# Full hybrid mLSTM and chunk-attention block: streamed fp16 hi/lo GEMMs, an overlapped adaLN/RMSNorm prologue, interleaved head generators and a fused output tail

A Trainium2 kernel in Tile, reviewed for correctness before it was run.

## The reference

~~~python
import jax, jax.numpy as jnp
from jax import lax
import numpy as np
D_MODEL = 2048
BATCH = 1
SEQ = 512
DEPTH = 1
CHUNK = 64
M_HEADS = 4
M_HEAD_DIM = 256
M_WIDTH = M_HEADS * M_HEAD_DIM
CONV_WIDTH = 4
FORGET_BIAS_LO = 3.0
FORGET_BIAS_HI = 6.0
A_HEADS = 8
A_HEAD_DIM = 128
A_WIDTH = A_HEADS * A_HEAD_DIM
LEFT_CHUNKS = 8
BAND = (LEFT_CHUNKS + 1) * CHUNK
MAX_REL = 128
N_REL = MAX_REL + CHUNK
N_BRANCH = 2
IN_COLS = 5 * M_WIDTH + 2 * M_HEADS + 4 * A_WIDTH + N_BRANCH * D_MODEL
EPS = 1e-6
kernel_name = "hybrid_mlstm_chunkattn_gated_block"
def rmsnorm(x, g):
    xf = x.astype(jnp.float32)
    y = xf * lax.rsqrt(jnp.mean(xf * xf, axis=-1, keepdims=True) + EPS)
    return (y * g).astype(x.dtype)
def to_heads(t, n_heads):
    b, s, _ = t.shape
    return t.reshape(b, s, n_heads, -1).transpose(0, 2, 1, 3)
def from_heads(t):
    b, h, s, dh = t.shape
    return t.transpose(0, 2, 1, 3).reshape(b, s, h * dh)
def split_columns(proj):
    sizes = [M_WIDTH] * 5 + [M_HEADS] * 2 + [A_WIDTH] * 4 + [D_MODEL] * N_BRANCH
    idx = [int(v) for v in np.cumsum(sizes)[:-1]]
    return jnp.split(proj, idx, axis=-1)
def causal_depthwise_conv(u, w, b):
    s = u.shape[1]
    up = jnp.pad(u, ((0, 0), (CONV_WIDTH - 1, 0), (0, 0)))
    out = b
    for tap in range(CONV_WIDTH):
        out = out + up[:, tap:tap + s] * w[tap]
    return out
def mlstm_cell(q, k, v, ig, lf):
    b_, h_, s_, dh = q.shape
    nc = s_ // CHUNK
    def chunks(t):
        return jnp.moveaxis(t.reshape(b_, h_, nc, CHUNK, *t.shape[3:]), 2, 0)
    tril = jnp.tril(jnp.ones((CHUNK, CHUNK), dtype=bool))
    def step(carry, inp):
        C, n, m = carry
        qc, kc, vc, ic, fc = inp
        bcum = jnp.cumsum(fc, axis=-1)
        d = jnp.where(tril, bcum[..., :, None] - bcum[..., None, :] + ic[..., None, :], -jnp.inf)
        inter = bcum + m[..., None]
        m_comb = jnp.maximum(jnp.max(d, axis=-1), inter)
        w_intra = jnp.exp(d - m_comb[..., None])
        w_inter = jnp.exp(inter - m_comb)
        s = jnp.einsum('bhtd,bhsd->bhts', qc, kc) * w_intra
        num = (jnp.einsum('bhts,bhsd->bhtd', s, vc)
               + w_inter[..., None] * jnp.einsum('bhvk,bhtk->bhtv', C, qc))
        den = jnp.sum(s, axis=-1) + w_inter * jnp.einsum('bhk,bhtk->bht', n, qc)
        h = num / jnp.maximum(jnp.abs(den), jnp.exp(-m_comb))[..., None]
        b_last = bcum[..., -1]
        g = b_last[..., None] - bcum + ic
        m_new = jnp.maximum(b_last + m, jnp.max(g, axis=-1))
        w_k = jnp.exp(g - m_new[..., None])
        w_c = jnp.exp(b_last + m - m_new)
        C_new = w_c[..., None, None] * C + jnp.einsum('bhs,bhsv,bhsk->bhvk', w_k, vc, kc)
        n_new = w_c[..., None] * n + jnp.einsum('bhs,bhsk->bhk', w_k, kc)
        return (C_new, n_new, m_new), h
    init = (jnp.zeros((b_, h_, dh, dh), jnp.float32),
            jnp.zeros((b_, h_, dh), jnp.float32),
            jnp.zeros((b_, h_), jnp.float32))
    _, hs = lax.scan(step, init, (chunks(q), chunks(k), chunks(v), chunks(ig), chunks(lf)))
    return jnp.moveaxis(hs, 0, 2).reshape(b_, h_, s_, dh)
def mlstm_branch(mq, mk, mv, mo, mz, mi, mf, b_if, conv_w, conv_b, mh_norm_g):
    dt = mv.dtype
    qk = jax.nn.silu(causal_depthwise_conv(jnp.concatenate([mq, mk], axis=-1), conv_w, conv_b))
    q_in, k_in = jnp.split(qk, 2, axis=-1)
    q = to_heads(q_in, M_HEADS).astype(jnp.float32)
    k = to_heads(k_in, M_HEADS).astype(jnp.float32) * (M_HEAD_DIM ** -0.5)
    v = to_heads(mv, M_HEADS).astype(jnp.float32)
    ig = (mi + b_if[:M_HEADS]).astype(jnp.float32).transpose(0, 2, 1)
    lf = jax.nn.log_sigmoid((mf + b_if[M_HEADS:]).astype(jnp.float32)).transpose(0, 2, 1)
    h = mlstm_cell(q, k, v, ig, lf)
    h = h * lax.rsqrt(jnp.mean(h * h, axis=-1, keepdims=True) + EPS)
    h = from_heads(h) * mh_norm_g
    h = h * jax.nn.sigmoid(mo.astype(jnp.float32))
    return (h * jax.nn.silu(mz.astype(jnp.float32))).astype(dt)
def chunk_attention_branch(aq, ak, av, az, rel_bias):
    b_, s_, _ = aq.shape
    nc = s_ // CHUNK
    q = to_heads(aq, A_HEADS) * (A_HEAD_DIM ** -0.5)
    k = to_heads(ak, A_HEADS)
    v = to_heads(av, A_HEADS)
    pad = ((0, 0), (0, 0), (LEFT_CHUNKS * CHUNK, 0), (0, 0))
    k_pad = jnp.pad(k, pad)
    v_pad = jnp.pad(v, pad)
    qi = jnp.arange(CHUNK)[:, None]
    kj = jnp.arange(BAND)[None, :]
    rel = jnp.clip(qi + LEFT_CHUNKS * CHUNK - kj, -(CHUNK - 1), MAX_REL) + (CHUNK - 1)
    bias = rel_bias[:, rel].astype(jnp.float32)
    def attend(j):
        qj = lax.dynamic_slice_in_dim(q, j * CHUNK, CHUNK, axis=2)
        kb = lax.dynamic_slice_in_dim(k_pad, j * CHUNK, BAND, axis=2)
        vb = lax.dynamic_slice_in_dim(v_pad, j * CHUNK, BAND, axis=2)
        valid = ((j - LEFT_CHUNKS) * CHUNK + jnp.arange(BAND)) >= 0
        s = jnp.einsum('bhqd,bhkd->bhqk', qj, kb).astype(jnp.float32) + bias
        s = jnp.where(valid, s, -jnp.inf)
        p = jax.nn.softmax(s, axis=-1)
        return jnp.einsum('bhqk,bhkd->bhqd', p.astype(vb.dtype), vb)
    out = lax.map(attend, jnp.arange(nc))
    out = out.transpose(1, 2, 0, 3, 4).reshape(b_, A_HEADS, s_, A_HEAD_DIM)
    return from_heads(out) * jax.nn.silu(az)
def hybrid_layer(x, c, w_ada, b_ada, norm_g, w_in, b_if, conv_w, conv_b, mh_norm_g,
                 rel_bias, w_proj_m, w_proj_a, w_out):
    mod = jax.nn.silu(c) @ w_ada + b_ada
    shift, scale, gate = jnp.split(mod, 3, axis=-1)
    h = rmsnorm(x, norm_g) * (1.0 + scale[:, None]) + shift[:, None]
    proj = h @ w_in
    (mq, mk, mv, mo, mz, mi, mf, aq, ak, av, az, g_m, g_a) = split_columns(proj)
    y_m = mlstm_branch(mq, mk, mv, mo, mz, mi, mf, b_if, conv_w, conv_b, mh_norm_g)
    y_a = chunk_attention_branch(aq, ak, av, az, rel_bias)
    merged = jax.nn.sigmoid(g_m) * (y_m @ w_proj_m) + jax.nn.sigmoid(g_a) * (y_a @ w_proj_a)
    return x + gate[:, None] * (merged @ w_out)
def setup_inputs(seed: int = 0) -> dict:
    key = jax.random.key(seed)
    ks = jax.random.split(key, 16)
    f32 = jnp.float32
    nrm = lambda k, shape: jax.random.normal(k, shape, f32)
    forget_b = jnp.linspace(FORGET_BIAS_LO, FORGET_BIAS_HI, M_HEADS).astype(f32)
    b_if = jnp.concatenate([0.1 * nrm(ks[6], (DEPTH, M_HEADS)),
                            forget_b[None] + 0.1 * nrm(ks[7], (DEPTH, M_HEADS))], axis=-1)
    return {
        "x": nrm(ks[0], (BATCH, SEQ, D_MODEL)),
        "c": nrm(ks[1], (BATCH, D_MODEL)),
        "w_ada": 0.5 * D_MODEL ** -0.5 * nrm(ks[2], (DEPTH, D_MODEL, 3 * D_MODEL)),
        "b_ada": 0.02 * nrm(ks[3], (DEPTH, 3 * D_MODEL)),
        "norm_g": 1.0 + 0.02 * nrm(ks[4], (DEPTH, D_MODEL)),
        "w_in": D_MODEL ** -0.5 * nrm(ks[5], (DEPTH, D_MODEL, IN_COLS)),
        "b_if": b_if,
        "conv_w": CONV_WIDTH ** -0.5 * nrm(ks[8], (DEPTH, CONV_WIDTH, 2 * M_WIDTH)),
        "conv_b": 0.02 * nrm(ks[9], (DEPTH, 2 * M_WIDTH)),
        "mh_norm_g": 1.0 + 0.02 * nrm(ks[10], (DEPTH, M_WIDTH)),
        "rel_bias": 0.1 * nrm(ks[11], (DEPTH, A_HEADS, N_REL)),
        "w_proj_m": M_WIDTH ** -0.5 * nrm(ks[12], (DEPTH, M_WIDTH, D_MODEL)),
        "w_proj_a": A_WIDTH ** -0.5 * nrm(ks[13], (DEPTH, A_WIDTH, D_MODEL)),
        "w_out": D_MODEL ** -0.5 * nrm(ks[14], (DEPTH, D_MODEL, D_MODEL)),
        "final_norm_g": 1.0 + 0.02 * nrm(ks[15], (D_MODEL,)),
    }
def reference(x, c, w_ada, b_ada, norm_g, w_in, b_if, conv_w, conv_b, mh_norm_g,
              rel_bias, w_proj_m, w_proj_a, w_out, final_norm_g):
    for layer in range(DEPTH):
        x = hybrid_layer(x, c, w_ada[layer], b_ada[layer], norm_g[layer], w_in[layer],
                         b_if[layer], conv_w[layer], conv_b[layer], mh_norm_g[layer],
                         rel_bias[layer], w_proj_m[layer], w_proj_a[layer], w_out[layer])
    return rmsnorm(x, final_norm_g)
_drawn_inputs = setup_inputs
def setup_inputs(seed=0):
    import zlib
    import numpy as np
    out = dict(_drawn_inputs(seed))
    spreads = {}
    factors = {'b_ada': 8.0,
     'norm_g': 8.0,
     'conv_w': 3.78,
     'conv_b': 8.0,
     'mh_norm_g': 8.0,
     'rel_bias': 8.0,
     'final_norm_g': 2.747}
    for name, (base, spread) in spreads.items():
        noise = np.random.default_rng([zlib.crc32(name.encode()), seed]).standard_normal(out[name].shape)
        drawn = base * np.exp(spread * noise) if base else spread * noise
        out[name] = __import__('jax').numpy.asarray(drawn.astype(out[name].dtype))
    for name, factor in factors.items():
        out[name] = (out[name] * factor).astype(out[name].dtype)
    return out
~~~

## The kernel

A first version; none has passed the check yet.

The kernel computes the whole gated block on one core. It keeps tokens on the free axis and runs the large GEMMs as three fp16 passes over power-of-two-scaled hi/lo splits, to hold near-fp32 accuracy. The adaLN matvec, RMSNorm, modulation and the first seven projection tiles are pipelined by groups of `k` in a hand-ordered prologue. The remaining weights stream through a DMA, square, scale and split pipeline, while generators interleave attention, mLSTM and the gate matvec between GEMMs.

~~~python
from contextlib import ExitStack
import numpy as np
import concourse.bass as bass
import concourse.tile as tile
from concourse import mybir
from concourse._compat import with_exitstack
F32 = mybir.dt.float32
F16 = mybir.dt.float16
BF16 = mybir.dt.bfloat16
I32 = mybir.dt.int32
U32 = mybir.dt.uint32
AF = mybir.ActivationFunctionType
ALU = mybir.AluOpType
AX = mybir.AxisListType
PSUM = bass.MemoryType.PSUM
P = 128
D = 2048
S = 512
KT = D // P
NT = S // P
M_H, M_DH, M_W = 4, 256, 1024
A_H, A_DH, A_W = 8, 128, 1024
CONV = 4
EPS = 1e-6
NEG = -1.0e30
OFF_MQ, OFF_MK, OFF_MV, OFF_MO, OFF_MZ = 0, 1024, 2048, 3072, 4096
OFF_GATE = 5120
OFF_AQ = 5128
OFF_AK, OFF_AV, OFF_AZ = OFF_AQ + 1024, OFF_AQ + 2048, OFF_AQ + 3072
OFF_GM = OFF_AQ + 4096
OFF_GA = OFF_GM + D
PRE = [("q", 0), ("k", 0), ("z", 0), ("q", 1), ("k", 1), ("z", 1), ("q", 2)]
NPRE = len(PRE)
A_OFF = {"q": OFF_AQ, "k": OFF_AK, "v": OFF_AV, "z": OFF_AZ}
M_OFF = {"mq": OFF_MQ, "mk": OFF_MK, "mv": OFF_MV, "mo": OFF_MO, "mz": OFF_MZ}
ATT = [("k", 2), ("q", 3), ("v", 0), ("z", 2), ("k", 3), ("v", 2), ("z", 3), ("q", 4), ("k", 4), ("z", 4),
       ("v", 4), ("q", 5), ("k", 5), ("z", 5), ("if", 0), ("q", 6), ("k", 6), ("z", 6), ("v", 6),
       ("q", 7), ("k", 7), ("z", 7)]
def plan():
    u = []
    for kind, h in ATT:
        u += [(kind, h, 0), (kind, h, 1)] if kind == "v" else [(kind, h, 0)]
    for h in range(M_H):
        for kind in ("mq", "mk", "mv", "mo", "mz"):
            u += [(kind, h, 0), (kind, h, 1)]
    for d in range(0, KT, 2):
        u += [("ga", d, 0), ("ga", d + 1, 0), ("pa", d, 0), ("gm", d, 0), ("gm", d + 1, 0), ("pm", d, 0)]
    for b in range(8):
        u += [("out", b, 0), ("out", b, 1)]
    return u
PAIRS = ("v", "mv", "out")
VC = M_DH + 2
N_WARM = 16
@with_exitstack
def block_kernel(ctx: ExitStack, tc: tile.TileContext, A, out):
    nc = tc.nc
    V, ACT, PE = nc.vector, nc.scalar, nc.tensor
    const = ctx.enter_context(tc.tile_pool(name="const", bufs=1))
    big = ctx.enter_context(tc.tile_pool(name="big", bufs=1))
    stage = ctx.enter_context(tc.tile_pool(name="stage", bufs=6))
    wp = ctx.enter_context(tc.tile_pool(name="wp", bufs=5))
    tp = ctx.enter_context(tc.tile_pool(name="tp", bufs=5))
    small = ctx.enter_context(tc.tile_pool(name="small", bufs=4))
    paux = ctx.enter_context(tc.tile_pool(name="paux", bufs=1, space=PSUM))
    pmm = ctx.enter_context(tc.tile_pool(name="pmm", bufs=3, space=PSUM))
    pa = ctx.enter_context(tc.tile_pool(name="pa", bufs=4, space=PSUM))
    def load_const(name, shape, pool=None):
        t = (pool or const).tile(shape, F32, name=name)
        nc.sync.dma_start(t, A[name])
        return t
    def tmp(name):
        return tp.tile([P, S + 4], F32, tag="t", name=name)
    def bank(name):
        return pa.tile([P, S], F32, tag="pa", name=name)
    def mm_bank(name):
        return pmm.tile([P, S], F32, tag="mm", name=name)
    hsp = big.tile([P, 2, KT, S], F16, tag="A", name="hsp")
    B = big.tile([P, KT + 1, S], F32, tag="B", name="B")
    xT = B[:, 0:KT, :]
    cT = load_const("cT", [P, KT])
    b_ada = load_const("b_ada", [P, 48])
    norm_g = load_const("norm_g", [P, KT])
    onesb = const.tile([P, P], BF16, name="onesb")
    V.memset(onesb, 1.0)
    junk = const.tile([P, 2048], BF16, name="junk")
    V.memset(junk[:, 0:S], 0.0)
    ones = const.tile([P, P], F32, name="ones")
    V.memset(ones, 1.0)
    mean = const.tile([P, P], F32, name="mean")
    V.memset(mean, 1.0 / D)
    eps = const.tile([P, 1], F32, name="eps")
    V.memset(eps, EPS)
    def times(a, col, imm, name, n=1):
        t = small.tile([P, n], F32, tag=f"tm{n}", name=f"tm_{name}", bufs=16)
        if col is None:
            V.tensor_scalar(t, a, imm, None, ALU.mult)
        else:
            V.tensor_scalar(t, a, col, imm, ALU.mult, ALU.mult)
        return t
    def tot_of(cols, name, tot=None):
        if tot is None:
            tot = paux.tile([P, 512], F32, tag="aux", name=f"tot_{name}")
        for m, c in enumerate(cols):
            PE.matmul(tot[:, 0:1], lhsT=ones if c.dtype == F32 else onesb, rhs=c, start=(m == 0), stop=(m == len(cols) - 1))
        return tot
    def scale_of(tot, name, pool=None):
        pool = pool or small
        u = small.tile([P, 1], U32, tag="u", name=f"u_{name}")
        V.tensor_scalar(u, tot[:, 0:1].bitcast(U32), 24, None, ALU.logical_shift_right)
        kw = {} if pool is const else {"bufs": 12}
        sc = pool.tile([P, 1], F32, name=f"sc_{name}", **({} if pool is const else dict(tag="sc", **kw)))
        V.tensor_scalar(sc.bitcast(I32), u, -8388608.0, 204.0 * 8388608.0, ALU.mult, ALU.add)
        inv = pool.tile([P, 1], F32, name=f"inv_{name}", **({} if pool is const else dict(tag="inv", **kw)))
        V.tensor_scalar(inv.bitcast(I32), u, 8388608.0, 50.0 * 8388608.0, ALU.mult, ALU.add)
        return sc, inv
    def split(hi, lo, src, s_):
        ACT.activation(hi, src, AF.Copy, scale=s_)
        V.scalar_tensor_tensor(lo, src, s_, hi, ALU.mult, ALU.subtract)
    units = plan()
    NU = len(units)
    lead = [0] * NU
    for i, (kind, _, part) in enumerate(units):
        lead[i] = i - 1 if kind in PAIRS and part == 1 else i
    size = [KT * 8 if kind == "if" else 2048 for kind, _, _ in units]
    st, ssq, tots, scs, W = {}, {}, {}, {}, {}
    at = dict(dma=0, sq=0, tot=0, sc=0, sp=0)
    def pair_end(n):
        n = min(n, NU)
        return n + 1 if n < NU and lead[n] != n else n
    def do_dma(n):
        while at["dma"] < min(n, NU):
            i = at["dma"]
            st[i] = stage.tile([P, 2048], F32, tag="stage", name=f"st_{i}")
            nc.sync.dma_start(st[i][:, 0:size[i]], A["w_if"] if units[i][0] == "if" else A["w_u"][wu_index(i)])
            at["dma"] += 1
    def wu_index(i):
        return i - 1 if i > UIF else i
    UIF = units.index(("if", 0, 0))
    def do_squares(n):
        n = pair_end(n)
        do_dma(n)
        while at["sq"] < n:
            i = at["sq"]
            ssq[i] = small.tile([P, 1], BF16, tag="ssq", name=f"ssq_{i}", bufs=8)
            with nc.allow_low_precision(reason="only the exponent of the sum is used"):
                ACT.activation(junk[:, 0:size[i]], st[i][:, 0:size[i]], AF.Square, accum_out=ssq[i])
            at["sq"] += 1
    def do_tots():
        while at["tot"] < at["sq"]:
            i = at["tot"]
            n = 2 if i + 1 < NU and lead[i + 1] == i else 1
            do_scales()
            tots[i] = tot_of([ssq[i + m] for m in range(n)], f"w{i}")
            at["tot"] += n
    def do_scales():
        while at["sc"] < at["tot"]:
            i = at["sc"]
            scs[i] = scale_of(tots[i], f"w{i}")
            at["sc"] += 1
            if i + 1 < NU and lead[i + 1] == i:
                scs[i + 1] = scs[i]
                at["sc"] += 1
    def do_split(n):
        while at["sp"] < min(n, at["sc"]):
            i = at["sp"]
            w = wp.tile([P, 2, 2048], F16, tag="w", name=f"w_{i}")
            c = slice(0, size[i])
            split(w[:, 0, c], w[:, 1, c], st[i][:, c], scs[i][0])
            W[i] = w
            at["sp"] += 1
    att_pool = tc.tile_pool(name="att", bufs=1)
    att = att_pool.__enter__()
    sb, fac = {}, {("z", 0): 0.5, ("z", 1): 0.5}
    def qkz_tile(kind, name):
        return att.tile([P, S], F32, tag=kind, name=name, bufs=2 if kind == "k" else 3)
    sc_c = const.tile([P, KT], F32, name="silu_c")
    th_c = small.tile([P, KT], F32, tag="thc", name="th_c", bufs=1)
    ACT.activation(th_c, cT, AF.Tanh, scale=0.5)
    V.scalar_tensor_tensor(sc_c, th_c, 1.0, cT, ALU.add, ALU.mult)
    V.tensor_scalar(sc_c, sc_c, 0.5, None, ALU.mult)
    wpre, ac = {}, {}
    groups = [(0,), (1,)] + [(k, k + 1) for k in range(2, KT - 2, 2)] + [(KT - 2,), (KT - 1,)]
    single = [g[0] for g in groups if len(g) == 1]
    n_pieces = [4 if len(g) == 2 or g[0] == KT - 1 else 2 for g in groups]
    adas = {g: [] for g in range(len(groups))}
    def ada_load(g, n=4):
        ks = groups[g]
        cols = 256 * len(ks)
        nj = KT // n_pieces[g]
        for m in range(len(adas[g]), min(len(adas[g]) + n, n_pieces[g])):
            t = stage.tile([P, 2048], F32, tag="stage", name=f"ada_{g}_{m}")
            o = m * nj * cols
            src = A["w_ada2"][ks[0] // 2 - 1] if len(ks) == 2 else A["w_ada1"][single.index(ks[0])]
            nc.sync.dma_start(t[:, 0:nj * cols], src[:, o:o + nj * cols])
            adas[g].append((t, m * nj, nj, cols))
    def wpre_load(k):
        w = wp.tile([P, 2, 2048], F16, tag="w", name=f"wpre_{k}").bitcast(F32).rearrange("p a b -> p (a b)")
        n = NPRE * P
        if k == 0:
            nc.sync.dma_start(w[:, 0:n], A["w_pre"][0][:, 0:n])
        else:
            nc.sync.dma_start(w[:, 0:2 * n], A["w_pre"][k // 2])
        wpre[k] = wpre[k + 1] = w
    def matvec(t, a, j0, nj, cols):
        for n in range(nj):
            j = j0 + n
            d, w = a[j % 2], t[:, n * cols:(n + 1) * cols]
            if j < 2:
                V.tensor_scalar(d, w, sc_c[:, j:j + 1], None, ALU.mult)
            else:
                V.scalar_tensor_tensor(d, w, sc_c[:, j:j + 1], d, ALU.mult, ALU.add)
            if j == KT - 1:
                V.tensor_tensor(a[0], a[0], a[1], ALU.add)
    def matvec_sum(a, cols, name, pm=None):
        if pm is None:
            pm = paux.tile([P, 512], F32, tag="aux", name=f"pm_{name}")
        for v in range(cols // P):
            PE.matmul(pm[:, v:v + 1], lhsT=a[:, v * P:(v + 1) * P], rhs=ones[:, 0:1], start=True, stop=True)
        return pm
    def acc(g, m0, m1):
        for t, j0, nj, cols in adas[g][m0:m1]:
            if j0 == 0:
                ac[g] = [qkz_tile(x, f"ac_{g}_{x}")[:, 0:cols] for x in "qz"]
            matvec(t, ac[g], j0, nj, cols)
    modc = const.tile([P, KT, 2], F32, name="modc")
    ssq_h = const.tile([P, KT], F32, name="ssq_h")
    def mod(g):
        ks = groups[g]
        c = slice(ks[0], ks[-1] + 1)
        pm = matvec_sum(ac[g][0], 256 * len(ks), f"ada{g}")
        V.tensor_tensor(modc[:, c, :], pm[:, 0:2 * len(ks)].rearrange("p (k e) -> p k e", e=2),
                        b_ada[:, 2 * ks[0]:2 * ks[0] + 2 * len(ks)].rearrange("p (k e) -> p k e", e=2), ALU.add)
        for k in ks:
            V.scalar_tensor_tensor(modc[:, k, 0:1], modc[:, k, 0:1], 1.0, norm_g[:, k:k + 1], ALU.add, ALU.mult)
            ACT.activation(xT[:, k, :], xT[:, k, :], AF.Identity, scale=modc[:, k, 0:1], bias=modc[:, k, 1:2])
            ACT.activation(junk[:, 0:S], xT[:, k, :], AF.Square, accum_out=ssq_h[:, k:k + 1])
    def xhat(k0, k1):
        for k in range(k0, min(k1, KT)):
            V.tensor_tensor(xT[:, k, :], xT[:, k, :], rstd, ALU.mult)
    ada_load(0)
    for k in range(0, KT, 2):
        nc.sync.dma_start(xT[:, k:k + 2, :], A["xT"][:, k:k + 2, :])
    wpre_load(0)
    ada_load(1)
    nc.sync.dma_start(wpre[0][:, NPRE * P:2 * NPRE * P], A["w_pre"][0][:, NPRE * P:2 * NPRE * P])
    ada_load(2, 1)
    wpre_load(2)
    ada_load(2, 1)
    ET = mybir.EngineType
    with tc.manual_schedule(engines={ET.PE, ET.DVE, ET.Activation}):
        warm = mm_bank("warm")
        for m in range(N_WARM):
            PE.matmul(warm, lhsT=onesb, rhs=junk[:, 0:S], start=True, stop=True)
        pss = bank("pss")
        acc(0, 0, 1)
        sq = {}
        for k in range(KT):
            sq[k] = tmp(f"sq_{k}")[:, 0:S]
            ACT.activation(sq[k], xT[:, k, :], AF.Square)
            if k == 1:
                acc(0, 1, 2)
            if k < 6:
                PE.matmul(pss, lhsT=mean, rhs=sq[k], start=(k == 0), stop=False)
            elif k % 2:
                V.tensor_tensor(sq[k], sq[k - 1], sq[k], ALU.add)
                PE.matmul(pss, lhsT=mean, rhs=sq[k], start=False, stop=(k == KT - 1))
        rstd = tmp("rstd")[:, 0:S]
        ACT.activation(rstd, pss, AF.Sqrt, bias=eps); V.reciprocal(rstd, rstd)
        xhat(0, 1)
        mod(0)
        xhat(1, 4)
    accs = [mm_bank(f"pre_{i}") if i < 3 else bank(f"pre_{i}") for i in range(NPRE)]
    def tiles(k, i0, i1):
        for i in range(i0, i1):
            o = (k % 2) * NPRE * P + i * P
            PE.matmul(accs[i], lhsT=wpre[k][:, o:o + P], rhs=xT[:, k, :], start=(k == 0), stop=(k == KT - 1))
    last = len(groups) - 1
    with tc.manual_schedule(engines={ET.PE, ET.DVE, ET.Activation}):
        for g, ks in enumerate(groups[:-1]):
            if g + 1 == last:
                do_dma(1)
            ada_load(g + 1)
            if g + 2 < last:
                ada_load(g + 2, 2)
                if groups[g + 2][0] % 2 == 0:
                    wpre_load(groups[g + 2][0])
            acc(g + 1, 0, n_pieces[g + 1])
            xhat(groups[g + 1][-1] + 1, groups[min(g + 2, last)][-1] + 1)
            if g + 1 == last:
                do_squares(1)
            for k in ks[:-1]:
                tiles(k, 0, NPRE)
            tiles(ks[-1], 0, 4)
            if g + 1 == last:
                do_tots()
                do_scales()
                do_split(1)
            mod(g + 1)
            tiles(ks[-1], 4, NPRE)
        do_dma(3)
        ident = load_const("ident", [P, P])
        tri = load_const("tri", [P, P], att)
        low = load_const("low", [P, P], att)
        sel = load_const("sel", [M_H, M_H, P], att)
        mask4 = load_const("mask4", [P, P], att)
        conv_w = load_const("conv_w", [P, KT, CONV])
        conv_b = load_const("conv_b", [P, KT])
        mh_g = load_const("mh_g", [P, M_W // P])
        bif = load_const("bif", [P, NT, 8])
    do_dma(6)
    k = KT - 1
    tiles(k, 0, 2)
    hs = const.tile([P, 1], F32, name="hs")
    V.tensor_reduce(hs, ssq_h, AX.X, ALU.add)
    tot_h = tot_of([hs], "h")
    s_h, i_h = scale_of(tot_h, "h", const)
    do_squares(2)
    tiles(k, 2, 6)
    do_tots()
    tiles(k, 6, NPRE)
    do_scales()
    def pre_out(i):
        kind, h = PRE[i]
        t = qkz_tile(kind, f"{kind}{h}")
        if kind == "q":
            V.tensor_scalar(t, accs[i], A_DH ** -0.5, None, ALU.mult)
        elif kind == "k":
            ACT.activation(t, accs[i], AF.Copy)
        else:
            th = tmp(f"th_z{h}")[:, 0:S]
            ACT.activation(th, accs[i], AF.Tanh, scale=0.5)
            V.scalar_tensor_tensor(t, th, 1.0, accs[i], ALU.add, ALU.mult)
        sb[kind, h] = t
    def split_h(k0, k1):
        for k in range(k0, k1):
            if k < 13:
                split(hsp[:, 0, k, :], hsp[:, 1, k, :], xT[:, k, :], s_h)
            else:
                nc.gpsimd.tensor_scalar(xT[:, k, :], xT[:, k, :], s_h, None, ALU.mult)
                ACT.activation(hsp[:, 0, k, :], xT[:, k, :], AF.Copy)
                nc.gpsimd.tensor_tensor(hsp[:, 1, k, :], xT[:, k, :], hsp[:, 0, k, :], ALU.subtract)
    pre_out(0)
    split_h(0, KT)
    h_hi, h_lo = hsp[:, 0], hsp[:, 1]
    def feat_mm(ps, w, xhi, xlo, nk, o=0, half=None):
        for k in range(nk):
            if half and k == nk // 2:
                half()
            hi, lo = w[:, 0, o + k * P:o + (k + 1) * P], w[:, 1, o + k * P:o + (k + 1) * P]
            PE.matmul(ps, lhsT=hi, rhs=xhi(k), start=(k == 0), stop=False)
            PE.matmul(ps, lhsT=hi, rhs=xlo(k), start=False, stop=False)
            PE.matmul(ps, lhsT=lo, rhs=xhi(k), start=False, stop=(k == nk - 1))
    def tok_step(ps, t, ws, x, k):
        w, c = ws[k // 8], slice((k % 8) * 256, (k % 8 + 1) * 256)
        ts = slice(t * P, (t + 1) * P)
        PE.matmul(ps, lhsT=x[:, 0, k, ts], rhs=w[:, 0, c], start=(k == 0), stop=False)
        PE.matmul(ps, lhsT=x[:, 0, k, ts], rhs=w[:, 1, c], start=False, stop=False)
        PE.matmul(ps, lhsT=x[:, 1, k, ts], rhs=w[:, 0, c], start=False, stop=(k == KT - 1))
    def tok_mm(ps, t, ws, x):
        for k in range(KT):
            tok_step(ps, t, ws, x, k)
    def xh(k):
        return h_hi[:, k, :]
    def xl(k):
        return h_lo[:, k, :]
    def yhi(o):
        return lambda k: B[:, o + k + 1, :].bitcast(F16)[:, 0:S]
    def ylo(o):
        return lambda k: B[:, o + k + 1, :].bitcast(F16)[:, S:2 * S]
    ssq_y = const.tile([P, 2, 8], F32, name="ssq_y")
    ssq_m = const.tile([P, KT], F32, name="ssq_m")
    gatec = const.tile([P, KT], F32, name="gatec")
    y_sc = {}
    lf = const.tile([P, NT, M_H], F32, name="lf")
    ig = const.tile([P, NT, M_H], F32, name="ig")
    gts = const.tile([P, NT, 8], F32, name="gts")
    ccol = const.tile([P, 10, M_H], F32, name="ccol")
    emc = const.tile([P, NT, M_H], F32, name="emc")
    P_, A_ = "P", "A"
    OFF = [0, 4, 7, 9]
    def attention():
        ROW = [0, 1, 3, 6]
        bias = {}
        def load_bias(h):
            if h < A_H:
                bias[h] = att.tile([P, S], F32, tag="bias", name=f"bias_{h}")
                nc.sync.dma_start(bias[h], A["bias"][h])
        load_bias(0)
        for h in range(A_H):
            if h == 6:
                yield from decays()
                yield P_
            while not (("q", h) in sb and ("k", h) in sb):
                yield P_
            q, k = sb["q", h], sb["k", h]
            ps = []
            for i in range(NT):
                n = (i + 1) * P
                p = bank(f"s_{h}_{i}")
                PE.matmul(p[:, 0:n], lhsT=q[:, i * P:(i + 1) * P], rhs=k[:, 0:n], start=True, stop=True)
                ps.append(p)
            yield A_
            s = att.tile([P, 10, P], F32, tag="wt", name=f"s_{h}")
            for i in range(NT):
                n = (i + 1) * P
                si = s[:, ROW[i]:ROW[i] + i + 1, :].rearrange("p a b -> p (a b)")
                V.tensor_tensor(si, ps[i][:, 0:n], bias[h][:, S - n:S], ALU.add)
                mx = small.tile([P, 1], F32, tag="mx", name=f"mx_{h}_{i}")
                V.tensor_reduce(mx, si, AX.X, ALU.max, negate=True)
                sm = small.tile([P, 1], F32, tag="sm", name=f"sm_{h}_{i}")
                ACT.activation(si, si, AF.Exp, bias=mx, accum_out=sm)
                V.reciprocal(sm, sm)
                V.tensor_scalar(si, si, sm, None, ALU.mult)
            load_bias(h + 1)
            yield P_
            pt = []
            for j in range(NT):
                p = pa.tile([P, NT, P], F32, tag="pa", name=f"pt_{h}_{j}")
                for i in range(j, NT):
                    PE.transpose(p[:, i - j, :], s[:, ROW[i] + j, :], ident)
                pt.append(p)
            yield A_
            pT = B[:, 4:7, :].rearrange("p a (b c) -> p (a b) c", c=P)
            for j in range(NT):
                d = pT[:, OFF[j]:OFF[j] + NT - j, :]
                if j % 2 == 0:
                    ACT.copy(d, pt[j][:, 0:NT - j, :])
                else:
                    V.tensor_copy(d, pt[j][:, 0:NT - j, :])
            yield P_
            while not (("v", h // 2) in sb and ("z", h) in sb):
                yield P_
            v, z = sb["v", h // 2], sb["z", h]
            vs = slice((h % 2) * A_DH, (h % 2 + 1) * A_DH)
            po = bank(f"o_{h}")
            for j in range(NT):
                PE.matmul(po[:, j * P:S], lhsT=v[:, j, vs], rhs=pT[:, OFF[j]:OFF[j] + NT - j, :],
                          start=(j == 0), stop=(j == NT - 1))
            yield A_
            y = B[:, 8 + h, :]
            V.scalar_tensor_tensor(y, po, fac["z", h], z, ALU.mult, ALU.mult)
            ACT.activation(junk[:, 0:S], y, AF.Square, accum_out=ssq_y[:, 1, h:h + 1])
            yield P_
    mz = {}
    pairs = [(j, i) for i in range(NT) for j in range(i)]
    acr = att.tile([M_H, S], F32, name="acr")
    def decays():
        while "if" not in sb:
            yield P_
        yield A_
        V.tensor_copy(ig, gts[:, :, 0:4])
        f = gts[:, :, 4:8]
        ab = small.tile([P, NT, M_H], F32, tag="ab", name="ab", bufs=1)
        ACT.activation(ab, f, AF.Abs)
        ACT.activation(ab, ab, AF.Exp, scale=-1.0)
        ACT.activation(ab, ab, AF.Ln, bias=1.0)
        V.scalar_tensor_tensor(lf, f, 0.0, ab, ALU.min, ALU.subtract)
        yield P_
        prs = []
        for name, src, rhs in (("lfr", lf, ident), ("igr", ig, ident), ("acr", lf, tri)):
            pr = bank(f"p_{name}")
            for t in range(NT):
                PE.matmul(pr[0:4, t * P:(t + 1) * P], lhsT=src[:, t, :], rhs=rhs, start=True, stop=True)
            prs.append(pr)
        pc = bank("p_cols")
        pcv = pc[:, 0:40].rearrange("p (n h) -> p n h", h=4)
        for n, (j, i) in enumerate(pairs):
            PE.matmul(pcv[:, n, :], lhsT=low, rhs=lf[:, j, :], start=True, stop=(i == j + 1))
            for m in range(j + 1, i):
                PE.matmul(pcv[:, n, :], lhsT=ones, rhs=lf[:, m, :], start=False, stop=(m == i - 1))
        for j in range(NT):
            PE.matmul(pcv[:, 6 + j, :], lhsT=tri, rhs=lf[:, j, :], start=True, stop=True)
        yield A_
        lfr, igr, mrow = (tmp(n)[0:M_H, 0:S] for n in ("lfr", "igr", "mrow"))
        for r, pr in zip((lfr, igr, acr), prs):
            V.tensor_copy(r, pr[0:4, :])
        V.tensor_tensor_scan(mrow, lfr, igr, 0.0, ALU.add, ALU.max)
        V.tensor_tensor(acr, acr, mrow, ALU.subtract)
        for n, (j, i) in enumerate(pairs):
            V.tensor_tensor(ccol[:, n, :], pcv[:, n, :], ig[:, j, :], ALU.add)
        V.tensor_tensor(ccol[:, 6:10, :], ig, pcv[:, 6:10, :], ALU.subtract)
        yield P_
        pm = bank("p_m")
        for i in range(NT):
            PE.transpose(pm[:, i * M_H:(i + 1) * M_H], mrow[:, i * P:(i + 1) * P], ident[0:M_H, 0:M_H])
        yield A_
        ACT.activation(emc, pm[:, 0:NT * M_H].rearrange("p (i h) -> p i h", h=M_H), AF.Exp, scale=-1.0)
    def mlstm():
        for h in range(M_H):
            yield P_
            pr = bank(f"pr{h}")
            PE.matmul(pr, lhsT=sel[:, h, :], rhs=acr, start=True, stop=True)
            yield A_
            wt = att.tile([P, 10, P], F32, tag="wt", name=f"wt{h}")
            dm = tmp(f"dm{h}")[:, 0:S].rearrange("p (i s) -> p i s", s=P)
            V.tensor_tensor(dm, pr.rearrange("p (i s) -> p i s", s=P), mask4[:, None, :].to_broadcast([P, NT, P]),
                            ALU.min)
            for n, (j, i) in enumerate(pairs):
                ACT.activation(wt[:, OFF[j] + i - j, :], pr[:, i * P:(i + 1) * P], AF.Exp,
                               bias=ccol[:, n, h:h + 1])
            for i in range(NT):
                ACT.activation(wt[:, OFF[i], :], dm[:, i, :], AF.Exp, bias=ccol[:, 6 + i, h:h + 1])
            while not (("mk", h, 1) in sb):
                yield A_
            yield P_
            kq = []
            for j in range(NT):
                n = (NT - j) * P
                ps = bank(f"kq{h}_{j}")
                for dt in range(2):
                    PE.matmul(ps[:, 0:n], lhsT=sb["mk", h, dt][:, j * P:(j + 1) * P], rhs=sb["mq", h, dt][:, j * P:S],
                              start=(dt == 0), stop=(dt == 1))
                kq.append(ps)
            yield A_
            for j in range(NT):
                n = (NT - j) * P
                sl = slice(OFF[j], OFF[j] + NT - j)
                V.scalar_tensor_tensor(wt[:, sl, :], kq[j][:, 0:n].rearrange("p (t s) -> p t s", s=P),
                                       1.0 / 64.0, wt[:, sl, :], ALU.mult, ALU.mult)
            while not (("mv", h) in sb):
                yield A_
            yield P_
            v = sb["mv", h]
            pn = [bank(f"pn{h}_{i}") for i in range(NT)]
            for i in range(NT):
                for j in range(i + 1):
                    PE.matmul(pn[i][:, 0:VC], lhsT=wt[:, OFF[j] + i - j, :], rhs=v[j // 2][:, j % 2, :],
                              start=(j == 0), stop=(j == i))
            yield A_
            dn = [small.tile([P, NT], F32, tag=f"dn{e}", name=f"dn{h}_{e}", bufs=2) for e in range(4)]
            for i in range(NT):
                V.tensor_copy(dn[0][:, i:i + 1], pn[i][:, M_DH:M_DH + 1])
            V.scalar_tensor_tensor(dn[1], dn[0], -1.0, emc[:, :, h], ALU.mult, ALU.max)
            V.tensor_tensor(dn[1], dn[1], dn[0], ALU.max)
            V.reciprocal(dn[1], dn[1])
            for i in range(NT):
                ACT.activation(junk[:, 0:M_DH], pn[i][:, 0:M_DH], AF.Square, scale=dn[1][:, i:i + 1],
                               accum_out=dn[2][:, i:i + 1])
            ACT.activation(dn[3], dn[2], AF.Sqrt, scale=1.0 / M_DH, bias=eps)
            V.reciprocal(dn[3], dn[3])
            V.tensor_tensor(dn[3], dn[3], dn[1], ALU.mult)
            hn = [tmp(f"hn{h}_{e}")[:, 0:S].rearrange("p (a b) -> p a b", b=M_DH) for e in range(2)]
            for i in range(NT):
                V.tensor_scalar(hn[i // 2][:, i % 2, :], pn[i][:, 0:M_DH], dn[3][:, i:i + 1], None, ALU.mult)
            yield P_
            ph = []
            for dt in range(2):
                p = bank(f"ph{h}_{dt}")
                for i in range(NT):
                    PE.transpose(p[:, i * P:(i + 1) * P], hn[i // 2][:, i % 2, dt * P:(dt + 1) * P], ident)
                ph.append(p)
            yield A_
            for dt in range(2):
                ACT.activation(B[:, 2 * h + dt, :], ph[dt], AF.Copy, scale=mh_g[:, 2 * h + dt:2 * h + dt + 1])
            mz[h] = True
            while not (("mz", h) in sb):
                yield A_
    def split_y(b):
        yield P_
        tot = None
        ys = small.tile([P, 1], F32, tag="ys", name=f"ys{b}", bufs=2)
        yield A_
        V.tensor_reduce(ys, ssq_y[:, b, :], AX.X, ALU.add)
        yield P_
        tot = tot_of([ys], f"y{b}", (bank if b == 0 else mm_bank)(f"tot_y{b}"))
        yield A_
        y_sc[b] = scale_of(tot, f"y{b}", const)
        for n, k in enumerate(range(7, -1, -1)):
            o = 8 * b + k
            split(yhi(o)(0), ylo(o)(0), B[:, o, :], y_sc[b][0])
            if n % 4 == 3:
                yield A_
        y_sc[b, "done"] = True
    def gates_of_w_ada():
        for g in range(4):
            a = None
            for j in range(0, KT, 4):
                t = stage.tile([P, 2048], F32, tag="stage", name=f"gst_{g}_{j}")
                nc.sync.dma_start(t, A["w_adag"][g][:, j * 512:(j + 4) * 512])
                yield A_
                yield A_
                if j == 0:
                    a = tmp(f"gac_{g}_0")[:, 0:S], tmp(f"gac_{g}_1")[:, 0:S]
                matvec(t, a, j, 4, 512)
            yield P_
            pm = matvec_sum(a[0], 512, f"g{g}", bank(f"pm_g{g}"))
            yield A_
            V.tensor_tensor(gatec[:, 4 * g:4 * g + 4], pm[:, 0:4], b_ada[:, 32 + 4 * g:36 + 4 * g], ALU.add)
    PSB = {}
    th_g = {}
    mt = {}
    gw = {}
    def gemm(i):
        kind, h, part = units[i]
        w = W[i]
        if kind in ("q", "k", "z", "mq", "mk", "mo", "mz", "ga", "gm"):
            PSB[i] = mm_bank(f"ps_{i}")
            feat_mm(PSB[i], w, xh, xl, KT, half=do_tots if i == 0 else None)
        elif kind in ("v", "mv"):
            ws = (W[lead[i]], W[lead[i] + 1])
            PSB[i] = mm_bank(f"ps_{i}")
            for n in range(2):
                tok_mm(PSB[i][:, n * 256:(n + 1) * 256], 2 * part + n, ws, hsp)
        elif kind == "if":
            PSB[i] = mm_bank(f"ps_{i}")
            for t in range(NT):
                for k in range(KT):
                    ps, ts = PSB[i][:, t * 8:(t + 1) * 8], slice(t * P, (t + 1) * P)
                    hi, lo = w[:, 0, k * 8:(k + 1) * 8], w[:, 1, k * 8:(k + 1) * 8]
                    PE.matmul(ps, lhsT=h_hi[:, k, ts], rhs=hi, start=(k == 0), stop=False)
                    PE.matmul(ps, lhsT=h_hi[:, k, ts], rhs=lo, start=False, stop=False)
                    PE.matmul(ps, lhsT=h_lo[:, k, ts], rhs=hi, start=False, stop=(k == KT - 1))
        elif kind in ("pa", "pm"):
            o = 8 if kind == "pa" else 0
            PSB[i] = [mm_bank(f"ps_{i}_{n}") for n in range(2)]
            for n in range(2):
                feat_mm(PSB[i][n], w, yhi(o), ylo(o), 8, o=n * 1024)
    def evac(i):
        kind, h, part = units[i]
        ps, inv = PSB.pop(i), scs[i][1]
        if kind in "qkz":
            t = qkz_tile(kind, f"{kind}{h}")
            if kind == "q":
                iwh = times(inv, i_h, 1.0, f"u{i}")
                V.tensor_scalar(t, ps, iwh, A_DH ** -0.5, ALU.mult, ALU.mult)
            elif kind == "k":
                iwh = times(inv, i_h, 1.0, f"u{i}")
                ACT.activation(t, ps, AF.Copy, scale=iwh)
            else:
                fac["z", h] = times(inv, i_h, 0.5, f"u{i}")
                th = tmp(f"th_z{h}")[:, 0:S]
                ACT.activation(th, ps, AF.Tanh, scale=fac["z", h])
                V.scalar_tensor_tensor(t, th, 1.0, ps, ALU.add, ALU.mult)
            sb[kind, h] = t
        elif kind == "v":
            iwh = times(inv, i_h, 1.0, f"u{i}")
            v = B[:, h % 4:h % 4 + 2, :].rearrange("p a (b c) -> p (a b) c", c=256)
            ACT.activation(B[:, h % 4 + part, :], ps, AF.Copy, scale=iwh)
            if part == 1:
                sb["v", h // 2] = v
        elif kind == "if":
            iwh = times(inv, i_h, 1.0, f"u{i}")
            V.scalar_tensor_tensor(gts, ps[:, 0:32].rearrange("p (t g) -> p t g", g=8), iwh, bif, ALU.mult, ALU.add)
            sb["if"] = True
        elif kind in ("mq", "mk"):
            iwh = times(inv, i_h, 1.0, f"u{i}")
            f_ = (0 if kind == "mq" else 8) + 2 * h + part
            u = tmp(f"u_{i}")
            V.memset(u[:, 0:3], 0.0)
            ACT.activation(u[:, 3:3 + S], ps, AF.Copy, scale=iwh)
            a = tmp(f"a_{i}")[:, 0:S]
            V.tensor_scalar(a, u[:, 0:S], conv_w[:, f_, 0:1], conv_b[:, f_:f_ + 1], ALU.mult, ALU.add)
            for tap in range(1, CONV):
                V.scalar_tensor_tensor(a, u[:, tap:tap + S], conv_w[:, f_, tap:tap + 1], a, ALU.mult, ALU.add)
            th = tmp(f"th_{i}")[:, 0:S]
            ACT.activation(th, a, AF.Tanh, scale=0.5)
            t = qkz_tile(kind[1], f"{kind}{h}_{part}")
            V.scalar_tensor_tensor(t, th, 1.0, a, ALU.add, ALU.mult)
            sb[kind, h, part] = t
        elif kind == "mv":
            iwh = times(inv, i_h, 1.0, f"u{i}")
            v = att.tile([P, 2, VC], F32, tag="qz"[part], name=f"mv{h}_{part}", bufs=3)
            nc.gpsimd.memset(v[:, :, M_DH:VC], 1.0)
            ACT.activation(v[:, :, 0:M_DH], ps.rearrange("p (a b) -> p a b", b=M_DH), AF.Copy, scale=iwh)
            mt["v", part] = v
            if part == 1:
                sb["mv", h] = mt["v", 0], mt["v", 1]
        elif kind == "mo":
            hz = times(inv, i_h, 0.5, f"u{i}")
            gw[part] = qkz_tile("z", f"mo{h}_{part}")
            ACT.activation(gw[part], ps, AF.Tanh, scale=hz)
        elif kind == "mz":
            hz = times(inv, i_h, 0.5, f"u{i}")
            th = tmp(f"th_{i}")[:, 0:S]
            ACT.activation(th, ps, AF.Tanh, scale=hz)
            V.scalar_tensor_tensor(th, th, 1.0, ps, ALU.add, ALU.mult)
            V.scalar_tensor_tensor(gw[part], gw[part], 1.0, th, ALU.add, ALU.mult)
            assert mz[h]
            y = B[:, 2 * h + part, :]
            V.scalar_tensor_tensor(y, y, times(hz, None, 0.5, f"gc{i}"), gw[part], ALU.mult, ALU.mult)
            if part == 1:
                sb["mz", h] = True
            ACT.activation(junk[:, 0:S], y, AF.Square, accum_out=ssq_y[:, 0, 2 * h + part:2 * h + part + 1])
        elif kind in ("ga", "gm"):
            t = tmp(f"thg_{i}")[:, 0:S]
            ACT.activation(t, ps, AF.Tanh, scale=times(inv, i_h, 0.5, f"u{i}"))
            th_g[kind, h] = t
        elif kind in ("pa", "pm"):
            b = 1 if kind == "pa" else 0
            cm = times(inv, y_sc[b][1], 0.5, f"u{i}")
            for n in range(2):
                t = th_g.pop(("g" + kind[1], h + n))
                V.scalar_tensor_tensor(t, t, 1.0, ps[n], ALU.add, ALU.mult)
                m = mt["m"][:, h + n, :]
                if b == 1:
                    V.tensor_scalar(m, t, cm, None, ALU.mult)
                else:
                    V.scalar_tensor_tensor(m, t, cm, m, ALU.mult, ALU.add)
                    ACT.activation(junk[:, 0:S], m, AF.Square, accum_out=ssq_m[:, h + n:h + n + 1])
    side = []
    def advance(phase):
        for e in list(side):
            if e[1] == phase:
                try:
                    e[1] = next(e[0])
                except StopIteration:
                    side.remove(e)
    def add(gen):
        side.append([gen, next(gen)])
    def heads():
        yield from attention()
        add_y = split_y(1)
        side.append([add_y, next(add_y)])
        yield from mlstm()
    FIRST_G = units.index(("ga", 0, 0))
    FIRST_O = units.index(("out", 0, 0))
    m_pool = None
    side.append([heads(), P_])
    for i in range(1, NPRE):
        pre_out(i)
    for i in range(FIRST_O):
        if i == FIRST_G + 1:
            att_pool.__exit__(None, None, None)
            m_pool = tc.tile_pool(name="mp", bufs=1)
            mt["m"] = m_pool.__enter__().tile([P, KT, S], F32, name="m32")
            add(split_y(0))
        if i == FIRST_G + 4:
            add(gates_of_w_ada())
        gemm(i)
        do_scales()
        if i > 0:
            evac(i - 1)
        advance(A_)
        do_dma(i + 6)
        if i == 0:
            do_split(2)
        do_squares(i + 5)
        do_split(i + 4)
        do_tots()
        advance(P_)
    assert not side, side
    evac(FIRST_O - 1)
    ms = const.tile([P, 1], F32, name="ms")
    V.tensor_reduce(ms, ssq_m, AX.X, ALU.add)
    do_scales()
    fb = B[:, 0:8, :].rearrange("p (a b) c -> p a (b c)", a=2)
    for g in range(4):
        pg = mm_bank(f"pgate{g}")
        for n in range(4):
            dg = tmp(f"dg{g}_{n}")[:, 0:P]
            V.tensor_scalar(dg, ident, gatec[:, 4 * g + n:4 * g + n + 1], None, ALU.mult)
            PE.matmul(pg[:, n * P:(n + 1) * P], lhsT=ones, rhs=dg, start=True, stop=True)
        V.tensor_copy(fb[:, 0, g * S:(g + 1) * S], pg)
    nc.sync.dma_start(fb[:, 1, :], A["fng"].partition_broadcast(P))
    tot_m = tot_of([ms], "m")
    s_m, i_m = scale_of(tot_m, "m", const)
    msp = big.tile([P, 2, KT, S], F16, tag="A", name="msp")
    for k in range(KT):
        split(msp[:, 0, k, :], msp[:, 1, k, :], mt["m"][:, k, :], s_m)
    m_pool.__exit__(None, None, None)
    fin = ctx.enter_context(tc.tile_pool(name="fin", bufs=1))
    xo = fin.tile([P, NT, D], F32, name="xo")
    for b in range(8):
        c = slice(b * 256, (b + 1) * 256)
        for t in range(NT):
            nc.sync.dma_start(xo[:, t, c], A["x"][t][:, c])
    ssq_o = const.tile([P, NT, 8], F32, name="ssq_o")
    iwm = {}
    def out_evac(t, b, ps):
        if b not in iwm:
            iwm[b] = times(scs[FIRST_O + 2 * b][1], i_m, 1.0, f"o{b}")
        c = slice(b * 256, (b + 1) * 256)
        tt = tmp(f"tt{t}_{b}")[:, 0:256]
        V.scalar_tensor_tensor(tt, ps[:, 0:256], iwm[b], fb[:, 0, c], ALU.mult, ALU.mult)
        V.tensor_tensor(xo[:, t, c], xo[:, t, c], tt, ALU.add)
        ACT.activation(junk[:, 0:256], xo[:, t, c], AF.Square, accum_out=ssq_o[:, t, b:b + 1])
        V.tensor_tensor(xo[:, t, c], xo[:, t, c], fb[:, 1, c], ALU.mult)
    pend = []
    for b in range(6):
        for part in range(2):
            i = FIRST_O + 2 * b + part
            ws = (W[FIRST_O + 2 * b], W[FIRST_O + 2 * b + 1])
            now = []
            if b == 0:
                if part == 0:
                    now = [(t, b, bank(f"po{t}_{b}")) for t in range(NT)]
                    for k in range(KT):
                        for t, _, ps in now:
                            tok_step(ps[:, 0:256], t, ws, msp, k)
            else:
                for t in (2 * part, 2 * part + 1):
                    ps = bank(f"po{t}_{b}")
                    tok_mm(ps[:, 0:256], t, ws, msp)
                    now.append((t, b, ps))
            do_scales()
            for e in pend:
                out_evac(*e)
            pend = now
            do_dma(i + 6)
            do_squares(i + 5)
            do_split(i + 4)
            do_tots()
    for e in pend:
        out_evac(*e)
    do_scales()
    do_split(NU)
    for t in range(NT):
        for b in (6, 7):
            ws = (W[FIRST_O + 2 * b], W[FIRST_O + 2 * b + 1])
            ps = bank(f"po{t}_{b}")
            tok_mm(ps[:, 0:256], t, ws, msp)
            out_evac(t, b, ps)
        r = small.tile([P, 1], F32, tag="r", name=f"r{t}")
        V.tensor_reduce(r, ssq_o[:, t, :], AX.X, ALU.add)
        ACT.activation(r, r, AF.Sqrt, scale=1.0 / D, bias=eps)
        V.reciprocal(r, r)
        for c in range(4):
            cs = slice(c * 512, (c + 1) * 512)
            if c % 2:
                ACT.activation(xo[:, t, cs], xo[:, t, cs], AF.Copy, scale=r)
            else:
                V.tensor_scalar(xo[:, t, cs], xo[:, t, cs], r, None, ALU.mult)
            nc.sync.dma_start(out[t][:, cs], xo[:, t, cs])
def _tiles(w, col, n):
    k = w.shape[0] // P
    return w[:, col:col + n].reshape(k, P, n).transpose(1, 0, 2).reshape(P, -1)
def _unit(i, w_in, kind, h, part):
    half = slice(part * D // 2, (part + 1) * D // 2)
    if kind == "v":
        return _tiles(w_in[half], OFF_AV + h * A_DH, 256)
    if kind == "mv":
        return _tiles(w_in[half], OFF_MV + h * M_DH, 256)
    if kind == "out":
        return _tiles(i["w_out"][0][half], h * 256, 256)
    if kind in ("pa", "pm"):
        w = i["w_proj_" + kind[1]][0]
        return np.concatenate([_tiles(w, d * P, P) for d in (h, h + 1)], 1)
    if kind in ("ga", "gm"):
        return _tiles(w_in, (OFF_GA if kind == "ga" else OFF_GM) + h * P, P)
    if kind in A_OFF:
        return _tiles(w_in, A_OFF[kind] + h * A_DH, P)
    return _tiles(w_in, M_OFF[kind] + h * M_DH + part * P, P)
def _layout(i):
    f = np.ascontiguousarray
    x, w_in, w_ada = i["x"][0], i["w_in"][0], i["w_ada"][0]
    a = {}
    a["x"] = f(x.reshape(NT, P, D))
    a["xT"] = f(x.T.reshape(KT, P, S).transpose(1, 0, 2))
    a["cT"] = f(i["c"][0].reshape(KT, P).T)
    pre = []
    for kind, h in PRE:
        o = A_OFF[kind] + h * A_DH
        pre += list(range(o, o + A_DH))
    wpre = w_in.reshape(8, 2, P, -1)[:, :, :, pre]
    a["w_pre"] = f(wpre.transpose(0, 2, 1, 3)).reshape(8, P, -1)
    a["w_u"] = np.stack([_unit(i, w_in, *u) for u in plan() if u[0] != "if"])
    a["w_if"] = f(w_in[:, OFF_GATE:OFF_GATE + 8].reshape(KT, P, 8).transpose(1, 0, 2)).reshape(P, -1)
    ada = w_ada.reshape(KT, P, 3, KT, P)
    ss = ada[:, :, 1::-1].transpose(3, 1, 0, 2, 4)
    a["w_ada2"] = f(ss[2:KT - 2].reshape(-1, 2, P, KT, 256).transpose(0, 2, 3, 1, 4)).reshape(-1, P, KT * 512)
    a["w_ada1"] = f(ss[[0, 1, KT - 2, KT - 1]]).reshape(4, P, KT * 256)
    a["w_adag"] = f(ada[:, :, 2].reshape(KT, P, 4, 512).transpose(2, 1, 0, 3)).reshape(4, P, -1)
    bt = i["b_ada"][0].reshape(3, KT, P)
    a["b_ada"] = f(np.concatenate([np.stack([bt[1], bt[0]], 1).reshape(2 * KT, P), bt[2]], 0).T)
    a["norm_g"] = f(i["norm_g"][0].reshape(KT, P).T)
    cw = i["conv_w"][0]
    a["conv_w"] = f(cw.T.reshape(KT, P, CONV).transpose(1, 0, 2))
    a["conv_b"] = f(i["conv_b"][0].reshape(KT, P).T)
    a["mh_g"] = f(i["mh_norm_g"][0].reshape(M_W // P, P).T)
    a["bif"] = f(np.broadcast_to(i["b_if"][0], (P, NT, 8)))
    a["fng"] = f(i["final_norm_g"])
    q = np.arange(P)[:, None]
    m = np.arange(S)[None, :] - 384
    idx = np.clip(q - m, -63, 128) + 63
    bias = i["rel_bias"][0][:, idx]
    bias[:, (q < 64) & (m >= 64)] = NEG
    a["bias"] = f(bias)
    r = np.arange(P)
    a["ident"] = np.eye(P, dtype=np.float32)
    a["tri"] = (r[:, None] <= r[None, :]).astype(np.float32)
    a["low"] = (r[:, None] > r[None, :]).astype(np.float32)
    a["mask4"] = np.where(r[:, None] <= r[None, :], 3.0e38, NEG).astype(np.float32)
    a["sel"] = f(np.broadcast_to(np.eye(M_H, dtype=np.float32)[:, :, None], (M_H, M_H, P)))
    return a
def kernel(**inputs):
    import concourse.bacc as _bacc
    from concourse.bass_utils import run_bass_kernel_spmd as _run
    arrs = _layout({k: np.asarray(v) for k, v in inputs.items()})
    nc = _bacc.Bacc("TRN2", target_bir_lowering=False, num_devices=1)
    arrays, args = {}, {}
    for name, a in arrs.items():
        arrays[f"in_{name}"] = a
        args[name] = nc.dram_tensor(f"in_{name}", a.shape, mybir.dt.from_np(a.dtype), kind="ExternalInput").ap()
    o = nc.dram_tensor("out_0", (NT, P, D), F32, kind="ExternalOutput").ap()
    with tile.TileContext(nc) as tc:
        block_kernel(tc, args, o)
    r = _run(nc, [arrays], core_ids=[0])
    return r.results[0]["out_0"].reshape(1, S, D)
~~~

## The check

The check is the build for the chip, then a run in the instruction-level simulator with its race detector on. The run must end, and the outputs must be finite and agree with the reference within bounds. The ways it can end:

A. it passes
B. a data race: two accesses to the same memory (SBUF, PSUM or DRAM) that nothing orders, a PSUM bank conflict among them
C. a semaphore race: a wait that different increments can meet, or an increment or clear that is not ordered with a wait and can change what the wait sees
D. deadlock or hang: instructions wait on each other for ever, whether the build finds the cycle, the simulator stops, or the run times out
E. NaN or inf turns up in an output or on the way
F. wrong values: finite, but they differ from the reference by more than the check allows
G. a read of memory that was never written or still holds another tile's data, or an access out of bounds
H. the build refuses the kernel: no space, an operand or instruction that the hardware rules do not allow, or a check of the builder such as low-precision accumulation
I. the chip stops the program with an error

## The review, before the run

**Least trusted: the prologue hand-off, `xhat`.** `xhat(k0, k1)` multiplies `xT[:, k, :]` by `rstd` in place and keeps no record of which `k` are done, so each `k` must be covered exactly once.

- `groups` is `(0,), (1,), (2,3), … (12,13), (14,), (15,)`.
- The first manual block calls `xhat(0, 1)`, `mod(0)`, `xhat(1, 4)`, which covers k = 0, 1, 2, 3.
- The second block calls `xhat(groups[g + 1][-1] + 1, groups[min(g + 2, last)][-1] + 1)`. At g=0 this is `xhat(2, 4)`, so k = 2 and 3 are scaled again.
- g=1 gives (4, 6) and g=7 gives (15, 16). Every other k is scaled once.
- `mod(2)` runs at g=1, after both multiplications, so nothing resets the data.
- The same overlap shows in `wpre_load(2)`, called before the first block and again at g=0. That one only wastes a slot and a DMA.

Features 256 to 511 therefore carry `x*rstd**2`. Over 2048 normal draws the mean square varies by about 3%, so `rstd` differs from 1 by about 1.6% per token, and up to about 5% in the worst tokens. With 2 of 16 feature tiles affected, every projection is off by roughly 0.5%.

`norm_g` is scaled by 8, so q and k are about 8.5 and the logits have a spread near 70. Logits then move by about half a unit, which changes rows whose top keys are close. v, the gates and the mLSTM inputs take the 0.5% directly. All of this is finite and ordered, so no race or NaN check sees it. The three-pass fp16 scheme suggests a bound far tighter than this.

**SBUF space.**
- stage 48 KiB, wp 40, tp about 10.2, big 66, const about 8, small about 2.5, plus `m32` or `xo` at 32: about 206.5 KiB.
- The Trainium skill's "SBUF" page gives about 208 KiB usable, so it fits with little to spare. `att` is smaller, about 29 KiB.

**PSUM.** 1 + 3 + 4 = 8 banks. Accumulation groups sharing a bank run one after another (`pcv`, `if`, `tok_mm`). The interleaved `b == 0` output uses four separate banks. No VectorE instruction takes two PSUM tensors.

**Slots and pacing, traced by trip.**
- Stage: DMA reaches unit i+5 and splits reach i+3, so about three of six slots are live, plus the gate loads.
- wp: at most five tiles, and the split of i+3 follows `gemm(i)`.
- k (2 slots): k2 is written at trip 1 after S of head 0 at trip 0; k3 at trip 6 after S of head 1 at trip 5. q and z with three slots close the same way.
- v lives in raw `B`: v4 overwrites `B[:, 0]` at trip 13, and head 1's PV is at trip 7. v6 overwrites `B[:, 2]` at trip 22, and head 3's PV is at trip 13.
- `assert mz[h]`: set at trip 34 for h=0, first tested at trip 35.
- `heads()` ends at trip 66, before `att_pool.__exit__` at 67.
- `split_y(0)` has written all eight tiles by trip 70, and `pm` reads them at 71.
- The gate generator ends near trip 105, before `assert not side` after trip 113.

**Manual blocks.** PE, DVE and ACT orders agree. Aux uses alternate write then read, and no wait points to a later instruction.

**In-place splits.** `split_y` goes from k=7 down, writing slot o+1 after its source was consumed. `B` has 17 rows for this.

**Numerics and layout found safe.**
- `sc` and `inv` are 2^(77-u) and 2^(u-77), exact inverses. Scaled data stays below the fp16 maximum.
- The conv taps, the 1/64 factor, bias index, chunk mask, scan stabiliser, denominator, `OFF` tables and adaLN column order all match the reference.
- Masked entries use -1e30 and finite maxima, so no NaN is expected.
- Reads of `st` and `w` for the `if` unit stop at its 128 columns.

**Chances:** A 6%, B 3%, C 1%, D 5%, E 2%, F 73%, G 2%, H 7%, I 1%.

Forecast: F

## The result

The version gave wrong values.

~~~text
output 0 (1, 512, 2048): relative error 6.552e-02 (under 2e-2 is asked for); farthest at (0, 153, 830): -1.1872392892837524 for 5.592278957366943
~~~

## The repair

A later version passed the same check. Against the failing version:

~~~diff
--- before.py
+++ after.py
@@ -175,9 +175,6 @@
         return att.tile([P, S], F32, tag=kind, name=name, bufs=2 if kind == "k" else 3)
     sc_c = const.tile([P, KT], F32, name="silu_c")
     th_c = small.tile([P, KT], F32, tag="thc", name="th_c", bufs=1)
-    ACT.activation(th_c, cT, AF.Tanh, scale=0.5)
-    V.scalar_tensor_tensor(sc_c, th_c, 1.0, cT, ALU.add, ALU.mult)
-    V.tensor_scalar(sc_c, sc_c, 0.5, None, ALU.mult)
     wpre, ac = {}, {}
     groups = [(0,), (1,)] + [(k, k + 1) for k in range(2, KT - 2, 2)] + [(KT - 2,), (KT - 1,)]
     single = [g[0] for g in groups if len(g) == 1]
@@ -225,6 +222,9 @@
     modc = const.tile([P, KT, 2], F32, name="modc")
     ssq_h = const.tile([P, KT], F32, name="ssq_h")
     def mod(g):
+        mod_cols(g)
+        mod_apply(g)
+    def mod_cols(g):
         ks = groups[g]
         c = slice(ks[0], ks[-1] + 1)
         pm = matvec_sum(ac[g][0], 256 * len(ks), f"ada{g}")
@@ -232,11 +232,18 @@
                         b_ada[:, 2 * ks[0]:2 * ks[0] + 2 * len(ks)].rearrange("p (k e) -> p k e", e=2), ALU.add)
         for k in ks:
             V.scalar_tensor_tensor(modc[:, k, 0:1], modc[:, k, 0:1], 1.0, norm_g[:, k:k + 1], ALU.add, ALU.mult)
+    def mod_apply(g):
+        for k in groups[g]:
             ACT.activation(xT[:, k, :], xT[:, k, :], AF.Identity, scale=modc[:, k, 0:1], bias=modc[:, k, 1:2])
             ACT.activation(junk[:, 0:S], xT[:, k, :], AF.Square, accum_out=ssq_h[:, k:k + 1])
     def xhat(k0, k1):
         for k in range(k0, min(k1, KT)):
             V.tensor_tensor(xT[:, k, :], xT[:, k, :], rstd, ALU.mult)
+    def tiles(k, i0, i1):
+        for i in range(i0, i1):
+            o = (k % 2) * NPRE * P + i * P
+            PE.matmul(accs[i], lhsT=wpre[k][:, o:o + P], rhs=xT[:, k, :], start=(k == 0), stop=(k == KT - 1))
+    last = len(groups) - 1
     ada_load(0)
     for k in range(0, KT, 2):
         nc.sync.dma_start(xT[:, k:k + 2, :], A["xT"][:, k:k + 2, :])
@@ -248,6 +255,10 @@
     ada_load(2, 1)
     ET = mybir.EngineType
     with tc.manual_schedule(engines={ET.PE, ET.DVE, ET.Activation}):
+        ACT.activation(th_c, cT, AF.Tanh, scale=0.5)
+        ACT.activation(small.tile([P, 1], F32, tag="mx", name="std_0"), eps, AF.Sqrt)
+        V.scalar_tensor_tensor(sc_c, th_c, 1.0, cT, ALU.add, ALU.mult)
+        V.tensor_scalar(sc_c, sc_c, 0.5, None, ALU.mult)
         warm = mm_bank("warm")
         for m in range(N_WARM):
             PE.matmul(warm, lhsT=onesb, rhs=junk[:, 0:S], start=True, stop=True)
@@ -259,23 +270,20 @@
             ACT.activation(sq[k], xT[:, k, :], AF.Square)
             if k == 1:
                 acc(0, 1, 2)
+            if k == 6:
+                mod_cols(0)
             if k < 6:
                 PE.matmul(pss, lhsT=mean, rhs=sq[k], start=(k == 0), stop=False)
             elif k % 2:
                 V.tensor_tensor(sq[k], sq[k - 1], sq[k], ALU.add)
                 PE.matmul(pss, lhsT=mean, rhs=sq[k], start=False, stop=(k == KT - 1))
         rstd = tmp("rstd")[:, 0:S]
-        ACT.activation(rstd, pss, AF.Sqrt, bias=eps); V.reciprocal(rstd, rstd)
+        ACT.activation(rstd, pss, AF.Sqrt, bias=eps)
+        V.reciprocal(rstd, rstd)
         xhat(0, 1)
-        mod(0)
-        xhat(1, 4)
-    accs = [mm_bank(f"pre_{i}") if i < 3 else bank(f"pre_{i}") for i in range(NPRE)]
-    def tiles(k, i0, i1):
-        for i in range(i0, i1):
-            o = (k % 2) * NPRE * P + i * P
-            PE.matmul(accs[i], lhsT=wpre[k][:, o:o + P], rhs=xT[:, k, :], start=(k == 0), stop=(k == KT - 1))
-    last = len(groups) - 1
-    with tc.manual_schedule(engines={ET.PE, ET.DVE, ET.Activation}):
+        mod_apply(0)
+        xhat(1, 2)
+        accs = [mm_bank(f"pre_{i}") if i < 3 else bank(f"pre_{i}") for i in range(NPRE)]
         for g, ks in enumerate(groups[:-1]):
             if g + 1 == last:
                 do_dma(1)
~~~

## Which parts matter

Each of these was run through the same check:

- the repair without its part at lines 178 to 180 (from `ACT.activation(th_c, cT, AF.Tanh, scale=0.5)`) of the failing version: passed the check
- only the part of the repair at lines 178 to 180 (from `ACT.activation(th_c, cT, AF.Tanh, scale=0.5)`) of the failing version: was refused by the build ("  line 892, in kernel: with tile.TileContext(nc) as tc:")
- only the part of the repair at lines 235 to 235 (from `ACT.activation(xT[:, k, :], xT[:, k, :], AF.Identity, scale=modc[:, k,`) of the failing version: was refused by the build ("  line 897, in kernel: with tile.TileContext(nc) as tc:")
- the repair without its part at lines 251 to 251 (from `warm = mm_bank("warm")`) of the failing version: was refused by the build ("  line 899, in kernel: with tile.TileContext(nc) as tc:")
- only the part of the repair at lines 240 to 240 (from `ada_load(0)`) of the failing version: gave wrong values, as before
- only the part of the repair at lines 251 to 251 (from `warm = mm_bank("warm")`) of the failing version: gave wrong values, as before

## Why

**The fault.** `xhat(k0, k1)` multiplies `xT[:, k, :]` by `rstd` in place and keeps no record of which `k` are done. Two calls cover the same tiles:

- The first manual block ends with `xhat(1, 4)`, which scales k = 1, 2, 3.
- The second block calls `xhat(groups[g + 1][-1] + 1, groups[min(g + 2, last)][-1] + 1)`. At g=0, `groups[1]` is `(1,)` and `groups[2]` is `(2, 3)`, so the call is `xhat(2, 4)` and scales k = 2 and 3 again.

`mod(2)`, which applies scale and shift to those tiles, is called at g=1, after both multiplications. Features 256 to 511 therefore enter it as `x*rstd**2`. Every later reader takes that data: the `PRE` tiles through `tiles`, and the later units that project `h` through `split_h`. Nothing is unordered or unwritten, so only the comparison of values can object.

**The size.** The mean square of 2048 normal draws varies by sqrt(2/2048), about 3.1%, so `rstd` is off 1 by about 1.6% per token. Two of the sixteen feature tiles carry that, which gives each projection an error of about 1.6% × sqrt(2/16), or 0.55%.

That alone is below the 2e-2 bound. The attention logits enlarge it: `norm_g` is multiplied by 8, the logits spread near 70, and an error of 0.55% in both q and k moves a logit by about half a unit. Softmax weights then change by a large fraction where the top keys are close. This fits a relative error of 6.552e-02 and single elements that are far off, but the reported number was not derived exactly.

**The repair.** `xhat(1, 4)` becomes `xhat(1, 2)`. The calls then cover 0, 1, (2, 3), (4, 5) and so on up to 14 and 15, each once, and at g=8 the range is empty. This cures the arithmetic and does not loosen any check. The smallest repair is that one change of bound (not run by itself).

**What the runs of parts show.**
- The repair without the deletion at 178 to 180 passed, so that deletion is not needed; the silu of `cT` is then just computed twice.
- The part at 251 alone, which adds that silu and an early `Sqrt` inside the manual block, left the values wrong.
- The part at 240 alone, which adds earlier copies of `tiles` and `last`, also left the values wrong.
- Three builds were refused: the deletion at 178 to 180 alone, the repair without the part at 251, and the part at 235 alone. By the code, the first two leave `sc_c` never written, and the third moves the activations and `ssq_h` into a function that nothing calls. Only a traceback line is shown, so the builder's reason is not confirmed. These refusals say nothing about the wrong values.

The split of `mod` into `mod_cols` and `mod_apply`, the early `mod_cols(0)`, and the merging of the two manual blocks change the order of work. By the code they do not change what is computed.

**Not settled.** No run isolates the hunk that holds `xhat(1, 2)`. It is identified by the arithmetic, and because no other part changes a computed value. Nor do the runs show how much of the error comes through attention and how much through the mLSTM branch or the gates.

## On a chip

The chip would carry out the same two multiplications and return the same kind of wrong result, with nothing in the program to raise an error. This rests on the code alone; no run on a chip is shown.

## The review in hindsight

The review named the cause and the letter. The deciding step was to evaluate both bounds of the loop's `xhat` call and set them beside the fixed call: "At g=0 this is `xhat(2, 4)`, so k = 2 and 3 are scaled again." It then closed the escape by checking that `mod(2)` comes after both multiplications.

One step was weaker. "The three-pass fp16 scheme suggests a bound far tighter than this" inferred the bound from the care taken over precision. The bound was 2e-2, and the 0.5% direct error in the projections would have been under it. The forecast really stood on the logit estimate, "Logits then move by about half a unit", which was not carried on to the output. The review also saw that the repeated `wpre_load(2)` was harmless; the repair leaves it in, and that version passed.

## What to carry to other kernels

When a software pipeline has hand-written first steps and a loop that works ahead, list the index range of every call, prologue and loop together, and check that each index is covered exactly once. A repeated load of the same bytes into a fresh tile, as here, costs a slot and a DMA, but a repeated in-place multiply changes the data, and checks of ordering or initialisation do not look at values. Before calling an error small, follow it through what comes later: a half-percent error in the projections can become several percent at the output when the logits are large.
